# A change to a kernel

A Trainium2 kernel in raw Bass. Each change is traced through the code before it is run; then its result is given, and at the end why.

## The inputs

From the reference program:

~~~python
D_MODEL = 1024
BATCH = 1
SEQ = 512
DEPTH = 1
CHUNK = 64
Q_BLOCK = 128
SB_HEADS = 8
SB_HEAD_DIM = 64
DA_HEADS = 4
DA_HEAD_DIM = 64
SB_WIDTH = SB_HEADS * SB_HEAD_DIM
DA_WIDTH = DA_HEADS * 2 * DA_HEAD_DIM
IN_WIDTH = 3 * SB_WIDTH + 3 * DA_WIDTH
N_BRANCH = 2
ROPE_THETA = 500000.0
ROPE_DIM = DA_HEAD_DIM // 4
D_FF = ((8 * D_MODEL // 3 + 255) // 256) * 256
EPS = 1e-6
NEG_INF = -1e30
DEPTH_2 = 2
N_A_LAYERS = DEPTH_2 // 2
N_B_LAYERS = DEPTH_2 - N_A_LAYERS
CONV_WIDTH = 31
FOX_HEADS = 16
FOX_HEAD_DIM = D_MODEL // FOX_HEADS
MEM_LEN = 256
MEM_HEADS = 4
MEM_HEAD_DIM = D_MODEL // MEM_HEADS
D_FF_2 = 4 * D_MODEL
RMS_EPS = 1e-6
LN_EPS = 1e-5
_drawn_inputs = setup_inputs
def setup_inputs(seed=0):
    out = dict(first_inputs(seed))
    for name, value in second_inputs(seed + 1).items():
        if name != "x":
            out[name + "_2"] = value
    return out
def setup_inputs(seed=0):
    import zlib
    import numpy as np
    out = dict(_drawn_inputs(seed))
    spreads = {}
    factors = {'g_mix': 2.729,
     'g_q': 4.988,
     'g_k': 6.311,
     'lam_q1': 8.0,
     'lam_k2': 3.271,
     'g_sub': 5.567,
     'b_gate': 8.0,
     'g_ffn': 4.05,
     'norm_mix_g_2': 4.217,
     'norm_mem_g_2': 8.0,
     'norm_memsrc_g_2': 8.0,
     'conv_pw1_b_2': 8.0,
     'conv_dw_b_2': 5.806,
     'conv_ln_g_2': 3.746,
     'conv_ln_b_2': 8.0,
     'conv_pw2_b_2': 3.119,
     'kv_norm_g_2': 7.291,
     'norm_ff_g_2': 3.988}
    for name, (base, spread) in spreads.items():
        noise = np.random.default_rng([zlib.crc32(name.encode()), seed]).standard_normal(out[name].shape)
        drawn = base * np.exp(spread * noise) if base else spread * noise
        out[name] = __import__('jax').numpy.asarray(drawn.astype(out[name].dtype))
    for name, factor in factors.items():
        out[name] = (out[name] * factor).astype(out[name].dtype)
    return out
~~~

## The kernel

This version passes the check below. Parts that the changes do not touch are left out, as marked.

~~~python
from contextlib import ExitStack
import numpy as np
import concourse.bass as bass
from concourse import mybir
P = 128
T = 512
D = 1024
KD = D // P
QB = T // P
MEM = 256
MB = MEM // P
FF1 = 2816
# ... lines 13 to 15 left out
PAIRS = SBW // P
FOX_PAIRS = D // P
FOX_HEADS = 16
# ... lines 19 to 35 stand in the diff
LN_EPS = 1e-5
NEG = -1e30
LAMBDA_INIT = 0.2
# ... lines 39 to 49 left out
COL = {}
# ... lines 51 to 58 left out
VEC_COLS = 4 * P
def bfloat16_bits(a):
    return (np.ascontiguousarray(a, np.float32).view(np.uint32) >> 16).astype(np.uint16)
def shape_constants():
# ... lines 63 to 70 left out
    before = (row < col).astype(np.float32)
# ... lines 72 to 77 left out
        for half in (0, 8):
            cos[base + half:base + half + 8] = np.cos(ang)
            sin[base + half:base + half + 8] = np.sin(ang) if half else -np.sin(ang)
    first = np.concatenate([later, before, half_mean, cos, sin], 1)
# ... lines 82 to 148 left out
    layer, n = divmod(i, MEM_LAYER)
    return layer, n // 2, n % 2 == 0
def mem_evac(i):
    layer, n = divmod(i, MEM_LAYER)
    return (2 * layer + n // 8) * 6 + (n % 8 // 2 if n % 2 == 0 else 4)
def build(nc, A, out, stop=None):
    with ExitStack() as ctx:
        BASE = (nc.sbuf_base + 63) // 64 * 64
        def at(name, kb, shape, dt=F32):
            return nc.alloc_sbuf_tensor_at("m_" + name, shape, dt, offset=BASE + int(kb * 1024))
# ... lines 159 to 162 left out
        WH = at("w_hi", 56, [P, 2, KD, P], F32R)
        WL = at("w_lo", 64, [P, 2, KD, P], F32R)
        XN = at("x_rows", 80, [P, QB, D])
# ... lines 166 to 168 left out
        OBH = at("ob_hi", 128, [P, PAIRS, T], F32R)
        OBL = at("ob_lo", 136, [P, PAIRS, T], F32R)
        FH = at("f_hi", 80, [P, 8, T], F32R)
# ... lines 172 to 182 stand in the diff
        CV = at("conv", 80, [P, KD, T])
        UP = at("padded", 96, [P, PAD + T])
        DIAG = at("tap_diagonals", 99, [P, PE_TAPS_LAST, P])
        MROWS = at("mem_rows", 186, [P, MB, D])
        CA = at("conv_a", 186, [P, T])
# ... lines 188 to 210 left out
        MX = at("mem_cols", 168, [P, KD, MEM])
# ... lines 212 to 271 left out
        LF = at("log_f", 190, [P, 4, T])
# ... lines 273 to 279 left out
        VEC = at("vec", 202.75, [P, VEC_COLS])
# ... lines 281 to 310 left out
        sw_io = [s.sw_io0, s.sw_io1, s.sw_io2]
        mem_low = nc.dram_tensor("mem_low", (MEM_UNITS, P, D), F32, kind="Internal").ap()
        W = {n: A[n].rearrange("l (k p) n -> l p k n", p=P) for n in
# ... lines 314 to 319 left out
        def _(sp):
            U = Units()
            def load(*halves):
                n = U.take()
                if n >= 2:
                    sp.wait_ge(s.w_lo, U.count(n - 1))
                for k0, src in halves:
                    k, c = src.shape[1], src.shape[2]
                    sp.dma_start(RAW[:, n % 2, k0:k0 + k, 0:c], src).then_inc(raw_in[n % 2], 16)
            def unit(w, col, k0=0, nk=KD, width=P):
                h = nk - 4
                c = slice(col, col + width) if isinstance(col, int) else bass.ds(col, width)
                load((0, w[:, k0:k0 + 4, c]), (4, w[:, k0 + 4:k0 + 4 + h, c]))
            def x_rows(half, done):
                for b in range(QB):
                    c = slice(half * T, (half + 1) * T)
                    sp.dma_start(XN[:, b, c], A["x"][0, b * P:(b + 1) * P, c]).then_inc(done, 16)
            always = A["always"].rearrange("p (a b) -> p a b", b=P)
            sp.dma_start(CON[:, 0:1, :], always[:, 0:1, :]).then_inc(s.con_in, 16)
            x_rows(0, s.x_in)
            sp.dma_start(VEC[:, 0:P], A["vectors"][:, 0:P]).then_inc(s.vec_in, 16)
# ... lines 341 to 345 left out
            def da_turned(n, t):
                x, turned, done = ((QN, QR, s.da_qr), (KN, KR, s.da_kr))[t]
                sp.wait_ge(s.da_staged, n * 3 + (t + 1))
                for base in (0, 64):
                    for a, b in ((0, 8), (8, 0)):
                        sp.dma_start(turned[base + a:base + a + 8, :], x[base + b:base + b + 8, :]).then_inc(done, 16)
            U.take()
            sp.dma_start(RAW[:, 0, 0:4, :], w_in[:, 0:4, 0:P]).then_inc(s.raw_first, 16)
            for k in (4, 6):
                sp.dma_start(RAW[:, 0, k:k + 2, :], w_in[:, k:k + 2, 0:P]).then_inc(raw_in[0], 16)
            x_rows(1, s.x_right_in)
            sp.dma_start(CON[:, 1:4, :], always[:, 1:4, :]).then_inc(s.x_right_in, 16)
            sp.dma_start(VEC[:, P:VEC_COLS], A["vectors"][:, P:VEC_COLS]).then_inc(s.x_right_in, 16)
# ... lines 359 to 364 left out
            sp.wait_ge(s.zeroed, 2)
# ... lines 366 to 392 left out
            def mem_raw(i, dst, done):
                w = mem_source(i)
                sp.dma_start(dst[:].rearrange("p (a b) -> p a b", a=w.shape[1]), w).then_inc(done, 16)
            def split_in(i):
                if i >= 3:
                    sp.wait_ge(sw_io[i % 3], 32 * (i // 3))
                mem_raw(i, SW[i % 3], sw_io[i % 3])
            def split_out(i):
                sp.wait_ge(s.sw_lo, i + 1)
# ... lines 402 to 414 stand in the diff
                if MEM_NTH[i] > 0:
                    sp.wait_ge(s.mem_done, i - MEM_SLOT[i - 1::-1].index(w))
                mem_raw(i, MW[w], mw_in[w])
                sp.dma_start(MWL[w][:].bitcast(F32), mem_low[i]).then_inc(mw_in[w], 16)
            def ffn_unit(name, m, k0=0, nk=KD):
                splits()
                unit(W[name][0], m * P, k0, nk)
            for g0, tiles in ((0, 8), (8, 8), (16, 6)):
                for m in range(g0, g0 + tiles):
# ... lines 424 to 458 stand in the diff
                for j in range(2):
                    unit(W["conv_pw2_w_2"][0], i * (2 * P) + (2 + j) * P)
            def memory_and_mlp(layer):
                square(W["mem_wq_2"][layer])
                square(W["mem_wo_2"][layer])
                w1, w2 = W["ff_w1_2"][layer], W["ff_w2_2"][layer]
                for g in range(FF2_GROUPS):
                    with U.loop(sp, 4, 2) as i:
# ... lines 467 to 479 left out
            for b in range(QB):
                sp.wait_ge(s.y_left, b + 1)
                sp.wait_ge(s.y_right, b + 1)
                sp.dma_start(out[0, b * P:(b + 1) * P, :], YR[:, b, :]).then_inc(s.y_out, 16)
            sp.wait_ge(s.y_out, 16 * QB)
        @block.gpsimd
        def _(pool):
            finals = [KD]
            def squares(x, ready, acc, width=T, done=None, tiles=KD):
# ... lines 489 to 497 left out
                last.then_inc(s.sumsq if done is None else done, 1)
# ... lines 499 to 510 left out
            for i, t in enumerate((LATER, BEFORE, HALF_MEAN)):
                pool.dma_start(t[:], A["first"][:, i * P:(i + 1) * P]).then_inc(s.first_in, 16)
            pool.dma_start(COS[:], A["first"][:, 3 * P:3 * P + T]).then_inc(s.first_in, 16)
            pool.dma_start(SIN[:], A["first"][:, 3 * P + T:3 * P + 2 * T]).then_inc(s.first_in, 16)
# ... lines 515 to 550 left out
            squares(MX, lambda k: pool.wait_ge(s.mem_cols, k // 2 + 1), ACCM, MEM, s.mem_sumsq)
            pool.wait_ge(s.mem_rs, 1)
            for k in range(KD):
                pool.tensor_tensor(MX[:, k, :], MX[:, k, :], RSM[:], ALU.mult).then_inc(s.mem_normed, 1)
            x_squares()
            for m in range(KD):
                total = SUMS[m % 2][:]
                for j in range(1, SUM_TAPS if m < KD - 1 else SUM_TAPS_LAST):
# ... lines 559 to 562 left out
                    pool.wait_ge(s.cv_prod, m * SUM_TAPS + j + 1)
                    pool.tensor_tensor(total, PROD[0][:] if j == 1 else total, PROD[j % 4][:], ALU.add)\
                        .then_inc(s.cv_added, 1)
# ... lines 566 to 573 left out
        def _(act):
            U = Units()
            norms, tiles = [1], [0]
            def split(v, user=2):
                act.wait_ge(raw_in[v % 2], U.count(2 * (v // 2 + 1), 16))
                if v >= 2:
                    act.wait_ge(s.unit_done, U.count(v - user + 1))
                act.activation(WH[:, v % 2], RAW[:, v % 2], ACT.Copy).then_inc(s.w_hi, 1)
            def split_home(home, j):
                def f():
                    v = U.n + 2 + j
                    act.wait_ge(raw_in[v % 2], 32 * (v // 2 + 1))
                    act.wait_ge(s.unit_done, U.n)
                    act.activation(home[0][:, v % 2], RAW[:, v % 2], ACT.Copy).then_inc(s.w_hi, 1)
                return f
            def step(evac, before=(), split_done=False, user=2):
# ... lines 590 to 594 left out
                act.wait_ge(s.unit_done, U.count(n + 1))
                if evac is not None:
                    evac(GB[n % 2], bank_free[n % 2])
            def norm(eps=EPSC, dst=None, src=TR):
# ... lines 599 to 608 left out
                act.activation(dst[:], dst[:], ACT.Exp, scale=-0.5).then_inc(done, 1)
# ... lines 610 to 624 left out
            def first_high(k):
                act.wait_ge(s.x_cols, k + 1)
                act.activation(HH[:, k, :], X_BANKS[k][:], ACT.Identity,
                               scale=VEC[:, COL["g_mix"] + k:COL["g_mix"] + k + 1]).then_inc(s.xg_hi, 1)
# ... lines 629 to 657 left out
            act.activation(ST[:, 12:16], ST[:, 8:12], ACT.Exp, scale=-0.5).then_inc(s.sumsq, 1)
# ... lines 659 to 663 left out
                def f():
                    act.wait_ge(sem_in, n + 1)
                    act.activation(dst[:].rearrange("p a b -> p (a b)"), src[:], ACT.Copy).then_inc(sem_out, 1)
# ... lines 667 to 672 left out
            def sb_constants():
                act.wait_ge(s.first_in, 16 * FIRST_LOADS)
                act.activation(MINUS_FROM[:], LATER[:], ACT.Copy).then_inc(s.sb_hi, 1)
                act.activation(MINUS_ONES[:], ONES, ACT.Copy, scale=-1.0).then_inc(s.sb_hi, 1)
            def sb_split(p):
                def f():
                    act.wait_ge(s.sb_staged, p * 3 + 2)
                    if p >= 2:
                        act.wait_ge(s.sb_c, (p - 1) * 8)
                    act.activation(QH[p % 2][:], QN[:], ACT.Copy).then_inc(s.sb_hi, 1)
                    act.activation(KH[p % 2][:], KN[:], ACT.Copy).then_inc(s.sb_hi, 1)
                return f
            def sb_pieces(p, prev, more=True):
# ... lines 686 to 697 left out
                def high(e):
                    def f():
                        for g in range(3):
                            act.wait_ge(s.sb_spm, p * 8 + (4 * e + g + 2))
                            act.activation(sb_part(SPH[e], g), SP[e][g][:], ACT.Copy).then_inc(s.sb_sh, 1)
# ... lines 703 to 713 left out
            def da_pieces(n, prev):
                def roots():
# ... lines 716 to 719 left out
                    for t in range(2):
                        act.activation(RSD[t][:], RSD[t][:], ACT.Exp, scale=-0.5).then_inc(s.da_rs, 1)
                def ex(b):
                    def f():
                        w = (b + 1) * P
                        for c, dst in enumerate((P1, P2)):
                            act.wait_ge(s.da_nm, n * 8 + (2 * b + c + 1))
                            act.activation(dst[:, b % 2, 0:w], SBK[(2 * b + c) % 4][:, 0:w], ACT.Exp, scale=-1.0,
                                           bias=ST[:, 8 * b + c:8 * b + c + 1],
                                           accum_out=ST[:, 8 * b + 2 + c:8 * b + 3 + c]).then_inc(s.da_exp, 1)
# ... lines 730 to 736 left out
                def f():
                    w = (b + 1) * P
                    act.wait_ge(s.da_tr, n * 4 + (b + 1))
                    act.activation(PT[:, b % 2, 0:w], TR[:, 0:w], ACT.Copy).then_inc(s.da_pt, 1)
# ... lines 741 to 748 left out
            def root_exp():
                act.activation(ST[:, 40:44], ST[:, 36:40], ACT.Exp, scale=-0.5).then_inc(s.da_ro, 1)
# ... lines 751 to 768 left out
            first = da_pieces(0, None)
# ... lines 770 to 775 left out
            with U.loop(act, 4, 2) as i:
                for j in range(2):
# ... lines 778 to 786 left out
                    step(merged, [act.drain, sigmoids])
            def idle(units):
                with U.loop(act, units // 2, 2):
                    step(None)
                    step(None)
            last_sums([(COL["g_ffn"], HH, HL)])
            norm()
# ... lines 794 to 809 stand in the diff
                    def silu(bank, free):
                        act.wait_ge(s.ff_scaled, done + i + 1)
                        act.activation(SG[:, j, :], SG[:, j, :], ACT.Silu).then_inc(s.ff_gate, 1)
# ... lines 813 to 815 left out
                    step(silu)
# ... lines 817 to 838 left out
            def mem_high(i):
                w = MEM_SLOT[i]
                act.wait_ge(mw_in[w], 32 * (MEM_NTH[i] + 1))
                act.activation(MWH[w][:], MW[w][:], ACT.Copy).then_inc(s.sw_hi, 1)
            def mem_out(i):
                layer, q, key = mem_unit(i)
                if key:
                    act.wait_ge(s.mem_done, i + 1)
                    act.activation(KT[layer][:, q, :], SBK[3][:, 0:MEM], ACT.Copy).then_inc(s.mem_out, 1)
                elif q % 4 == 3:
                    act.wait_ge(s.mem_done, i + 1)
                    for b in range(MB):
                        act.activation(MV[layer][:, b, q // 4 * T:(q // 4 + 1) * T], SBK[1 + b][:], ACT.Copy)\
                            .then_inc(s.mem_out, 1)
            def products(m, first, last, n=SUM_TAPS, beside=0):
                at_start = isinstance(m, int) and m == 0
                if first == 0:
                    act.wait_ge(s.cv_u, m + 1)
                for j in range(first, last):
                    if j >= 4:
                        act.wait_ge(s.cv_added, m * (SUM_TAPS - 1) + max(j - 4, 1))
                    elif not at_start:
                        act.wait_ge(s.cv_added, (m - 1) * (SUM_TAPS - 1) + SUM_TAPS - 4 + j)
                    k = TAPS - beside - n + j
# ... lines 863 to 887 stand in the diff
                    c = TAP_COL + KD * (TAPS - PE_TAPS_LAST + j) + KD - 1
                    act.activation(DIAG[:, j, :], IDENT, ACT.Identity, scale=VEC[:, c:c + 1])\
                        .then_inc(s.cv_diag, 1)
            conv_steps(0)
# ... lines 892 to 906 stand in the diff
                if k >= 2:
                    act.wait_ge(s.ln_sq_used, k - 1)
                act.activation((LG, CA)[k % 2][:], CV[:, k, :], ACT.Square).then_inc(s.ln_sq, 1)
            norm(eps=EPSL, src=OB)
            for k in range(KD):
                act.wait_ge(s.ln_t, k + 1)
                if k >= 2:
                    act.wait_ge(s.ln_lo, k - 1)
                act.activation((LY, CG)[k % 2][:], H32[:, k % 2, :], ACT.Silu,
# ... lines 916 to 922 stand in the diff
                y = 16 * layer + 4 * n
                def ex(b):
                    act.wait_ge(s.me_nm, y + b + 1)
                    act.activation(MP[:, b % 2, :], SBK[b % 2][:, 0:MEM], ACT.Exp, scale=1.0 / 16,
                                   bias=ST[:, b:b + 1], accum_out=ST[:, 8 + b:9 + b]).then_inc(s.me_exp, 1)
                def pt(b):
                    act.wait_ge(s.me_tr, y + b + 1)
                    act.activation(MPT[:, b % 2, :], TR[:, 0:MEM], ACT.Copy).then_inc(s.me_pt, 1)
# ... lines 931 to 1001 left out
                    def f():
                        act.wait_ge(s.fx_staged, p * 3 + 2)
                        if not isinstance(p, int) or p > 0:
                            act.wait_ge(s.fx_s, p * 8)
                        act.activation(FQH[:], FQN[:], ACT.Copy).then_inc(s.fx_hi, 1)
                        act.activation(FKH[:], FKN[:], ACT.Copy).then_inc(s.fx_hi, 1)
# ... lines 1008 to 1010 left out
                        def f():
                            w = (x // 2 + 1) * P
                            act.wait_ge(s.fx_nm, p * 8 + (x + 1))
                            act.activation(FP[:, x % 2, 0:w], SBK[x % 4][:, 0:w], ACT.Exp, scale=-1.0,
                                           bias=ST[:, x:x + 1], accum_out=ST[:, 8 + x:9 + x]).then_inc(s.fx_exp, 1)
                        return f
                    def pt(g):
                        def f():
                            n = sum(x // 2 + 1 for x in FOX_TURNS[g])
                            act.wait_ge(s.fx_tr, p * 6 + (g + 1))
                            act.activation(fox_pt(FOX_TURNS[g][0], 0, n), TR[:, 0:n * P], ACT.Copy).then_inc(s.fx_pt, 1)
# ... lines 1022 to 1039 left out
            for b in range(QB):
                act.activation(YR[:, b, T:D], SBK[b][:], ACT.Copy, scale=ST[:, 44 + b:45 + b]).then_inc(s.y_right, 1)
            assert U.n == TOTAL, (U.n, TOTAL)
        @block.vector
        def _(dve):
# ... lines 1045 to 1051 left out
                def f():
                    v = U.n + 2 + j
                    dve.wait_ge(s.w_hi, v + 1)
                    dve.tensor_tensor(home[1][:, v % 2], RAW[:, v % 2], home[0][:, v % 2].bitcast(F32), ALU.subtract)\
                        .then_inc(s.w_lo, 1)
                return f
            def step(evac, before=(), between=(), bank=None, split_done=False):
# ... lines 1059 to 1061 left out
                if evac is not None:
                    dve.wait_ge(s.unit_done, U.count(n + 1))
# ... lines 1064 to 1071 left out
            def scaled(dst, scale=None, done=None, ready=None):
# ... lines 1073 to 1148 left out
                def f():
                    for i, (full, hi, lo) in enumerate(((QN, QH, QL), (KN, KH, KL))):
                        dve.wait_ge(s.sb_hi, p * 2 + (i + 3))
                        dve.tensor_tensor(lo[p % 2][:], full[:], hi[p % 2][:].bitcast(F32), ALU.subtract)\
                            .then_inc(s.sb_cur, 1)
                return f
            def sb_pieces(p, prev, more=True):
                def softplus(e):
                    def f():
                        dve.wait_ge(s.sb_l, p * 2 + (e + 1))
                        for g in range(3):
                            dve.scalar_tensor_tensor(out=SP[e][g][:], in0=sb_bank(e, g), scalar=0.0,
                                                     in1=sb_part(T1[e], g), op0=ALU.max, op1=ALU.add)\
                                .then_inc(s.sb_sp, 1)
                    return f
                def low(e):
                    def f():
                        for g in range(3):
                            dve.wait_ge(s.sb_sh, p * 6 + (3 * e + g + 1))
                            dve.tensor_tensor(SPL[e][g][:], SP[e][g][:], sb_part(SPH[e], g).bitcast(F32),
                                              ALU.subtract).then_inc(s.sb_sl, 1)
# ... lines 1170 to 1208 left out
            def da_pieces(n, prev, more=True):
                def normal(t):
                    def f():
                        dve.wait_ge(s.da_rs, n * 2 + (t + 1))
                        dve.tensor_tensor((Q, K)[t][:], (QN, KN)[t][:], RSD[t][:], ALU.mult).then_inc(s.da_cur, 1)
                        dve.drain()
                    return f
                def mx(b):
                    def f():
                        w = (b + 1) * P
                        for c in range(2):
                            z = SBK[(2 * b + c) % 4][:, 0:w]
                            dve.wait_ge(s.da_s, n * 8 + (2 * b + c + 1))
                            dve.tensor_tensor_reduce(out=z, in0=z, in1=NEG_CHUNK[:, T - w:T], scale=-0.125,
                                                     scalar=-LOWEST, op0=ALU.add, op1=ALU.min,
                                                     accum_out=ST[:, 8 * b + c:8 * b + c + 1]).then_inc(s.da_nm, 1)
                    return f
                def cm(b):
                    def f():
# ... lines 1228 to 1235 left out
                        dve.scalar_tensor_tensor(out=out, in0=a, scalar=r[:, 0:1], in1=c,
                                                 op0=ALU.mult, op1=ALU.subtract).then_inc(s.da_p, 1)
# ... lines 1238 to 1249 left out
            def staged(qn, kn, vn, sem, turned, scale=None):
# ... lines 1251 to 1253 left out
                return [scaled(qn[:], scale, sem), scaled(kn[:], None, sem), scaled(vn[:], None, sem, ready)]
# ... lines 1255 to 1306 left out
            def to_stream(final=True, bias=None, gains=(), pieces=None, ahead=False, third=None):
# ... lines 1308 to 1322 left out
                with U.loop(dve, 2 if ahead else 4, 2) as i:
                    for j in range(2):
                        m = i * 2 + (4 + j if ahead else j)
                        step(residual(m, final, bias, gains, base), pieces(m) if pieces else ())
                        gained(m, gains, base)
            to_stream(gains=[(COL["g_ffn"], HH, HL)])
            normed()
# ... lines 1330 to 1338 stand in the diff
            def memory_low(k, layer):
# ... lines 1340 to 1346 stand in the diff
                    j = i % 2
                    def hidden(bank, free):
                        f = F[:, j, :]
# ... lines 1350 to 1355 left out
                        dve.tensor_tensor(FL[:, i, :], f, FH[:, i, :].bitcast(F32), ALU.subtract).then_inc(s.ff_lo, 1)
# ... lines 1357 to 1372 left out
            DVE_TAPS = TAPS - SUM_TAPS
# ... lines 1374 to 1390 left out
            def tile_done(m, n):
                x = CV[:, m, :]
                dve.wait_ge(s.cv_tap, DVE_TAPS * m + n)
                dve.wait_ge(s.cv_added, m * (SUM_TAPS - 1) + (SUM_TAPS if m < KD - 1 else SUM_TAPS_LAST) - 1)
# ... lines 1395 to 1399 left out
                    dve.wait_ge(s.cv_pe, 1)
                    last = dve.tensor_tensor(x, GB[0][:], x, ALU.add)
# ... lines 1402 to 1408 stand in the diff
                    dve.scalar_tensor_tensor(out=up, in0=CA[:], scalar=span(VEC[:], m + COL["conv_pw1_b_2"], 1),
                                             in1=CG[:], op0=ALU.add, op1=ALU.mult).then_inc(s.cv_u, 1)
                    dve.drain()
                def chunk(j):
                    def f():
                        if prev is None:
                            return
                        taps(prev, cut[j], cut[j + 1])
# ... lines 1417 to 1431 stand in the diff
                conv_steps(m, m - 1)
            taps(KD - 1, 0, TAPS - PE_TAPS_LAST - SUM_TAPS_LAST)
            tile_done(KD - 1, TAPS - PE_TAPS_LAST - SUM_TAPS_LAST)
            dve.wait_ge(s.ln_mean, 1)
            for k in range(KD):
                dve.tensor_tensor(CV[:, k, :], CV[:, k, :], TR[:], ALU.subtract).then_inc(s.ln_c, 1)
# ... lines 1438 to 1447 left out
            for j in range(2):
# ... lines 1449 to 1452 left out
                dve.tensor_tensor(WLM[:, j], RAW[:, v % 2], WHM[:, j].bitcast(F32), ALU.subtract).then_inc(s.w_lo, 1)
# ... lines 1454 to 1462 left out
            def memory_pieces(layer, n):
# ... lines 1464 to 1476 left out
                def ol():
                    for t, bank in enumerate((OB, SBK[2])):
                        dve.wait_ge(s.me_oh, 8 * layer + 2 * n + t + 1)
                        dve.tensor_tensor(OL[:, 2 * n + t, :], bank[:], OH[:, 2 * n + t, :].bitcast(F32),
                                          ALU.subtract).then_inc(s.me_out, 1)
# ... lines 1482 to 1528 left out
            for layer in range(2):
# ... lines 1530 to 1554 left out
                def forget_parts():
                    dve.wait_ge(s.fg, 6)
                    rest, high_rows, high = LF[:, 0, :], LF[:, 1, :], LF[:, 3, :].bitcast(F32R)
# ... lines 1558 to 1566 left out
                def fox_current(p):
                    def f():
                        for i, (full, hi, lo) in enumerate(((FQN, FQH, FQL), (FKN, FKH, FKL))):
                            dve.wait_ge(s.fx_hi, p * 2 + (i + 1))
                            dve.tensor_tensor(lo[:], full[:], hi[:].bitcast(F32), ALU.subtract).then_inc(s.fx_cur, 1)
# ... lines 1572 to 1580 left out
                        def f():
                            w = (x // 2 + 1) * P
                            dve.wait_ge(s.fx_s, p * 8 + (x + 1))
                            z = SBK[x % 4][:, 0:w]
                            dve.tensor_tensor_reduce(out=z, in0=z, in1=NEG_CAUSAL[:, T - w:T], scale=-1.0,
                                                     scalar=-LOWEST, op0=ALU.add, op1=ALU.min,
                                                     accum_out=ST[:, x:x + 1]).then_inc(s.fx_nm, 1)
                        return f
                    def nr(x):
                        def f():
                            probs = FP[:, x % 2, 0:(x // 2 + 1) * P]
                            dve.wait_ge(s.fx_exp, p * 8 + (x + 1))
                            dve.reciprocal(ST[:, 24 + x:25 + x], ST[:, 8 + x:9 + x])
                            dve.drain()
                            dve.tensor_scalar(probs, probs, ST[:, 24 + x:25 + x], None, ALU.mult).then_inc(s.fx_p, 1)
# ... lines 1596 to 1621 left out
        def _(pe):
# ... lines 1623 to 1626 left out
            def unit(terms, ready=None, hooks=None, n=T, spare=None, weights=(WH, WL)):
                u = U.take()
                r, bank = u % 2, GB[u % 2]
                high, low = weights
# ... lines 1631 to 1671 left out
                def f():
                    pe.wait_ge(s.x_right_in, 16 * (QB + 2))
                    if k >= 6:
                        pe.wait_ge(s.x_final, k - 5)
                    x_columns(k)
# ... lines 1677 to 1695 left out
                def f():
                    pe.wait_ge(sem_in, need)
                    for b in range(QB):
                        last = turn(dst[:, b * P:(b + 1) * P], src[:, b * P:(b + 1) * P])
                    last.then_inc(sem_out, 1)
                return f
            def turned_o(src, sem_in, need, sem_out, dst=TR):
                def f():
                    pe.wait_ge(sem_in, need)
                    for b in range(QB):
                        last = turn(dst[:, b * P:(b + 1) * P], src[:, b, :])
                    last.then_inc(sem_out, 1)
# ... lines 1708 to 1744 left out
                    def f():
                        pe.wait_ge(s.sb_cur, p * 2 + 2)
                        if p > 0:
                            pe.wait_ge(s.sb_sum, (p - 1) * 6 + (2 if i == 0 else 6))
                        if i == 3:
                            pe.wait_ge(s.sb_z, p * 8 + 4)
                        scores(Z_ORDER[i])
# ... lines 1752 to 1785 left out
                def f():
                    pe.wait_ge(s.da_pt, n * 4 + (b + 1))
                    if b == 0 and (not isinstance(n, int) or n > 0):
                        pe.wait_ge(s.da_on, n)
                    for j in range(b + 1):
                        last = pe.matmul(OB[:, b * P:(b + 1) * P], PT[:, b % 2, j * P:(j + 1) * P], V[:, j, :],
                                         start=(j == 0), stop=(j == b))
                    last.then_inc(s.da_av, 1)
# ... lines 1794 to 1805 left out
                    def f():
                        pe.wait_ge(s.da_sq, n * 2 + (t + 1))
                        if t == 0 and isinstance(n, int) and n == 0:
                            pe.wait_ge(s.sb_sum, PAIRS * 6)
                        pe.matmul(SBK[t][:], HALF_MEAN[:], SQD[:, t, :], start=True, stop=True).then_inc(s.da_ms, 1)
# ... lines 1811 to 1856 left out
                def f():
                    pe.wait_ge(s.y_gained, k + 1)
                    if k == 4:
                        pe.wait_ge(s.y_copied, QB)
                    for b in range(QB):
                        last = turn(SBK[b][:, k % 4 * P:(k % 4 + 1) * P], YG[:, k, b * P:(b + 1) * P])
                    last.then_inc(s.y_turned, 1)
# ... lines 1864 to 1876 left out
            def square_behind(hi, lo, sem, base, hooks, early, home, spare, spare_free=None):
# ... lines 1878 to 1900 left out
                for u in three:
                    for k in range(early, KD):
                        last = product(u, k)
                    last.then_inc(s.unit_done, 1)
# ... lines 1905 to 1908 left out
            def square_paired(hi, lo, sem):
# ... lines 1910 to 1913 left out
                for k in range(KD):
                    pe.wait_ge(sem, k + 1)
                    for u in both:
# ... lines 1917 to 1920 left out
                        if k == KD - 1:
                            last.then_inc(s.unit_done, 1)
# ... lines 1923 to 1929 left out
            for tiles1 in (8, 8, 6):
# ... lines 1931 to 1937 left out
                if done == 0:
                    pe.wait_ge(s.mem_in, 16)
                    for k in range(KD // 2):
                        for i in range(2):
                            for b in range(MB):
                                last = turn(SBK[k][:, i * MEM + b * P:i * MEM + (b + 1) * P],
# ... lines 1944 to 1947 left out
                    mean_of(ACCM, s.mem_ms)
                square(FH, FL, s.ff_lo, done, tiles1)
                done += tiles1
# ... lines 1951 to 1957 stand in the diff
                high, low = (x[w][:].rearrange("p (a b) -> p a b", b=P if key else T) for x in (MWH, MWL))
                if key:
# ... lines 1960 to 1968 stand in the diff
                    for j in range(2):
# ... lines 1970 to 1978 stand in the diff
                pe.wait_ge(s.cv_tile, m + 1)
                first, last = isinstance(m, int) and m == 0, isinstance(m, int) and m == KD - 1
                return pe.matmul(TR[:], MEAN, pick(CV, m), start=first, stop=last)
            def last_taps():
                pe.wait_ge(s.cv_u, KD)
                pe.wait_ge(s.cv_diag, PE_TAPS_LAST)
                for j in range(PE_TAPS_LAST):
                    k = TAPS - PE_TAPS_LAST + j
                    mm = pe.matmul(GB[0][:], DIAG[:, j, :], UP[:, k:k + T], start=(j == 0), stop=(j == PE_TAPS_LAST - 1))
                mm.then_inc(s.cv_pe, 1)
            def conv_units(m):
                if m == 0:
# ... lines 1991 to 2000 stand in the diff
            for m in range(1, KD):
                conv_units(m)
            for i in range(MEM_TAIL, MEM_TAIL + 2):
                mem_product(i)
            conv_mean(KD - 2)
            last_taps()
            for i in range(MEM_TAIL + 2, MEM_TAIL + 4):
# ... lines 2008 to 2016 left out
            pe.wait_ge(s.mem_out, mem_evac(MEM_UNITS - 1) + 2)
# ... lines 2018 to 2031 left out
                    def f():
                        pe.wait_ge(s.me_p, y + b + 1)
                        if y + b > 0:
                            pe.wait_ge(s.me_pt, y + b)
                        for j in range(MB):
                            last = turn(TR[:, j * P:(j + 1) * P], MP[:, b % 2, j * P:(j + 1) * P])
                        last.then_inc(s.me_tr, 1)
# ... lines 2039 to 2077 left out
            for layer in range(2):
# ... lines 2079 to 2096 left out
                def fox_hooks(p, prev):
# ... lines 2098 to 2133 left out
                    def av(half):
                        def f():
                            pe.wait_ge(s.fx_pt, p * 6 + (2, 6)[half])
# ... lines 2137 to 2185 left out
~~~

## The check

Each version is built for the chip and then run in the instruction-level simulator with its race detector on. The run must end, and the outputs must be finite and agree with the reference within bounds. A version can fail by a data race, a semaphore race, a deadlock, NaN or inf, wrong values, a read of memory that it has not written, or a refusal by the build. The simulator fills memory that was never written with NaN and refuses most reads of bytes that still belong to an earlier tile.

## Change 1, to the kernel above

~~~diff
--- before.py
+++ after.py
@@ -19,17 +19,16 @@
 MEM_HEADS = 4
 TAPS = 31
 SUM_TAPS = 13
-SUM_TAPS_LAST = 8
+SUM_TAPS_LAST = 10
 PAD = TAPS - 1
 MEM_UNITS = 32
 MEM_LAYER = MEM_UNITS // 2
-MEM_SPLIT_FIRST = 4
+MEM_SPLIT_AT = (4, 6, 8, 10, 12, 14) + tuple(range(16, 24)) + tuple(range(24, 40, 2)) + tuple(range(40, 48)) + (48, 50)
 MEM_TILES = ((0, 4),) + tuple((3 * m + 1, 3 * m + 4) for m in range(1, KD))
 MEM_TAIL = MEM_TILES[-1][1]
-MEM_TURN = 5
-MEM_SLOT = [i % 4 for i in range(MEM_UNITS - 3)] + [2, 3, 4]
+MEM_SLOT = [i % 3 for i in range(MEM_UNITS - 2)] + [3, 4]
 MEM_NTH = [MEM_SLOT[:i].count(MEM_SLOT[i]) for i in range(MEM_UNITS)]
-PE_TAPS_LAST = 9
+PE_TAPS_LAST = 3
 FIRST_LOADS = 13
 LOWEST = -3e38
 EPS = 1e-6
@@ -172,11 +171,11 @@
         FL = at("f_lo", 96, [P, 8, T], F32R)
         SG = at("f_gate", 112, [P, 2, T])
         F = at("f_full", 116, [P, 2, T])
-        MNH = at("mn_hi", 72, [P, KD, MEM], F32R)
+        MNH = [at(f"mn_hi{i}", kb, [P, KD, MEM], F32R) for i, kb in enumerate((72, 207))]
         MNL = [at(f"mn_lo{i}", kb, [P, KD, MEM], F32R) for i, kb in enumerate((112, 104))]
-        MW = [at(f"mem_w{i}", kb, [P, D]) for i, kb in enumerate((128, 136, 207, 190, 16))]
-        MWH = [at(f"mem_w_high{i}", kb, [P, D], F32R) for i, kb in enumerate((128, 136, 207, 190, 16))]
-        MWL = [at(f"mem_w_low{i}", kb, [P, D], F32R) for i, kb in enumerate((132, 140, 211, 215, 20))]
+        MW = [at(f"mem_w{i}", kb, [P, D]) for i, kb in enumerate((128, 136, 190, 16, 32))]
+        MWH = [at(f"mem_w_high{i}", kb, [P, D], F32R) for i, kb in enumerate((128, 136, 190, 16, 32))]
+        MWL = [at(f"mem_w_low{i}", kb, [P, D], F32R) for i, kb in enumerate((132, 140, 215, 20, 36))]
         SW = [at(f"mem_raw{i}", 144 + 4 * i, [P, D]) for i in range(3)]
         SWL = [at(f"mem_raw_lo{i}", 144 + 4 * i, [P, D], F32R) for i in range(3)]
         SWH = [at(f"mem_raw_hi{i}", 156 + 4 * i, [P, D], F32R) for i in range(2)]
@@ -402,13 +401,14 @@
                 sp.dma_start(mem_low[i], SWL[i % 3][:].bitcast(F32)).then_inc(sw_io[i % 3], 16)
             ffn = U.n
             split_at = {}
-            for i in range(MEM_UNITS):
-                split_at.setdefault(ffn + MEM_SPLIT_FIRST + 2 * i + 1, []).append(lambda i=i: split_in(i))
-                split_at.setdefault(ffn + MEM_SPLIT_FIRST + 2 * i + 6, []).append(lambda i=i: split_out(i))
+            for i, n in enumerate(MEM_SPLIT_AT):
+                split_at.setdefault(ffn + n + 5, []).append(lambda i=i: split_out(i))
+            for i, n in enumerate(MEM_SPLIT_AT):
+                split_at.setdefault(ffn + n + 3, []).append(lambda i=i: split_in(i))
             def splits():
+                if U.n == ffn + MEM_SPLIT_AT[0] + 3:
+                    sp.wait_ge(s.unit_done, ffn)
                 for f in split_at.pop(U.n, ()):
-                    if U.n == ffn + MEM_SPLIT_FIRST + 1:
-                        sp.wait_ge(s.unit_done, ffn)
                     f()
             def mem_load(i):
                 w = MEM_SLOT[i]
@@ -424,35 +424,28 @@
                     ffn_unit("w_ffn_gate", m)
                     ffn_unit("w_ffn_up", m)
                 if g0 == 16:
-                    for i in range(2):
+                    assert not split_at
+                    for i in range(3):
+                        sp.wait_ge(sw_io[i], 32 * ((MEM_UNITS - 1 - i) // 3 + 1))
+                    for i in range(3):
                         mem_load(i)
                 for m in range(KD):
                     ffn_unit("w_ffn_down", m, g0, tiles)
-            def conv_loads(m):
-                for half in (0, D):
-                    splits()
-                    unit(W["conv_pw1_w_2"][0], m * P + half)
+            def conv_loads(m, freed=()):
+                for half in range(2):
+                    if m < KD:
+                        unit(W["conv_pw1_w_2"][0], m * P + half * D)
+                    else:
+                        unit(W["conv_pw2_w_2"][0], half * P)
+                    for i in freed[:1] if half == 0 else freed[1:]:
+                        mem_load(i + 3)
             conv_loads(0)
-            sp.wait_ge(s.unit_done, U.n - 2)
-            mem_load(2)
             conv_loads(1)
-            while split_at:
-                for f in split_at.pop(min(split_at)):
-                    f()
-            for i in range(3):
-                sp.wait_ge(sw_io[i], 32 * ((MEM_UNITS - 1 - i) // 3 + 1))
-            mem_load(3)
-            for m in range(2, KD):
-                for i in range(*MEM_TILES[m - 2]):
-                    mem_load(i + 4)
-                conv_loads(m)
-            conv_done = U.n
-            for i in range(*MEM_TILES[KD - 2]):
-                mem_load(i + 4)
-            for j in range(2):
-                unit(W["conv_pw2_w_2"][0], j * P)
-            for i in range(MEM_TILES[-1][0] + 4, MEM_UNITS):
-                if MEM_SLOT[i] == 4:
+            conv_done = U.n + 2 * (KD - 2)
+            for m in range(2, KD + 1):
+                conv_loads(m, range(*MEM_TILES[m - 2]))
+            for i in (25, 26, 27, 30, 31, 28, 29):
+                if i == 30:
                     sp.wait_ge(s.unit_done, conv_done)
                 mem_load(i)
             with U.loop(sp, 3, 2) as i:
@@ -794,16 +787,16 @@
             done = 0
             ffn = U.n
             def split_high():
-                i, odd = divmod(U.n - 1 - ffn - MEM_SPLIT_FIRST, 2)
-                if odd or not 0 <= i < MEM_UNITS:
+                if U.n - 1 - ffn not in MEM_SPLIT_AT:
                     return
+                i = MEM_SPLIT_AT.index(U.n - 1 - ffn)
                 act.wait_ge(sw_io[i % 3], 32 * (i // 3) + 16)
                 if i >= 2:
                     act.wait_ge(s.sw_lo, i - 1)
                 act.activation(SWH[i % 2][:], SW[i % 3][:], ACT.Copy).then_inc(s.sw_hi, 1)
             def memory_high(k, layer):
                 c = COL["norm_memsrc_g_2"] + KD * layer + k
-                act.activation(MNH[:, k, :], MX[:, k, :], ACT.Identity, scale=VEC[:, c:c + 1]).then_inc(s.mn, 1)
+                act.activation(MNH[layer][:, k, :], MX[:, k, :], ACT.Identity, scale=VEC[:, c:c + 1]).then_inc(s.mn, 1)
             for tiles1 in (8, 8, 6):
                 for i in range(tiles1):
                     j = i % 2
@@ -863,25 +856,29 @@
                     act.activation(PROD[j % 4][:], UP[:, k:k + T], ACT.Identity,
                                    scale=span(VEC[:], m + (TAP_COL + KD * k), 1)).then_inc(s.cv_prod, 1)
             def conv_steps(m):
+                first, last = MEM_TILES[m]
                 if m == 0:
                     norm()
                 else:
                     products(m - 1, 0, SUM_TAPS // 2)
-                    mem_out(MEM_TILES[m - 1][1] - 1)
-                if m == MEM_TURN:
-                    act.wait_ge(s.mem_done, MEM_LAYER)
-                    for k in range(KD):
-                        memory_high(k, 1)
+                    mem_out(first - 1)
+                mem_high(first)
                 step(None)
-                for i in range(*MEM_TILES[m]):
+                for i in range(first + 1, min(last, first + 3)):
                     mem_high(i)
+                mem_out(first)
                 if m > 0:
                     products(m - 1, SUM_TAPS // 2, SUM_TAPS)
+                if 1 <= m <= 4:
+                    for k in range(2 * m - 2, 2 * m):
+                        memory_high(k, 1)
                 step(None)
                 act.wait_ge(s.cv_g, m + 1)
                 act.activation(CG[:], CG[:], ACT.Sigmoid, bias=span(VEC[:], m + (COL["conv_pw1_b_2"] + KD), 1))\
                     .then_inc(s.cv_sig, 1)
-                for i in range(MEM_TILES[m][0], MEM_TILES[m][1] - 1):
+                for i in range(first + 3, last):
+                    mem_high(i)
+                for i in range(first + 1, last - 1):
                     mem_out(i)
             def last_diagonals():
                 for j in range(PE_TAPS_LAST):
@@ -892,15 +889,20 @@
             last_diagonals()
             for m in range(1, KD):
                 conv_steps(m)
-            for i in range(MEM_TAIL, MEM_TAIL + 3):
-                mem_high(i)
-            mem_out(MEM_TAIL - 1)
-            products(KD - 1, 0, SUM_TAPS_LAST // 2, SUM_TAPS_LAST, PE_TAPS_LAST)
-            mem_high(MEM_TAIL + 3)
-            products(KD - 1, SUM_TAPS_LAST // 2, SUM_TAPS_LAST, SUM_TAPS_LAST, PE_TAPS_LAST)
-            for i in range(MEM_TAIL, MEM_TAIL + 4):
-                mem_out(i)
-            for i in range(MEM_TAIL + 4, MEM_UNITS):
+            last = SUM_TAPS_LAST, PE_TAPS_LAST
+            products(KD - 1, 0, 4, *last)
+            mem_high(25)
+            mem_high(26)
+            mem_out(24)
+            products(KD - 1, 4, 7, *last)
+            mem_high(27)
+            products(KD - 1, 7, SUM_TAPS_LAST, *last)
+            mem_out(25)
+            mem_out(26)
+            mem_high(28)
+            mem_out(27)
+            mem_out(28)
+            for i in range(29, MEM_UNITS):
                 mem_high(i)
             for k in range(KD):
                 act.wait_ge(s.ln_c, k + 1)
@@ -916,7 +918,7 @@
                                bias=VEC[:, COL["conv_ln_b_2"] + k:COL["conv_ln_b_2"] + k + 1]).then_inc(s.ln_y, 1)
                 act.drain()
                 act.activation(OH[:, k, :], (LY, CG)[k % 2][:], ACT.Copy).then_inc(s.ln_hi, 1)
-            for i in range(MEM_TAIL + 4, MEM_UNITS):
+            for i in range(29, MEM_UNITS):
                 mem_out(i)
             last_sums([(COL["norm_mem_g_2"], HH, HL)], conv=True)
             def memory_pieces(layer, n):
@@ -1330,9 +1332,9 @@
             done = 0
             ffn = U.n
             def split_low():
-                i, odd = divmod(U.n - 2 - ffn - MEM_SPLIT_FIRST, 2)
-                if odd or not 0 <= i < MEM_UNITS:
+                if U.n - 2 - ffn not in MEM_SPLIT_AT:
                     return
+                i = MEM_SPLIT_AT.index(U.n - 2 - ffn)
                 dve.wait_ge(s.sw_hi, i + 1)
                 dve.tensor_tensor(SWL[i % 3][:], SW[i % 3][:], SWH[i % 2][:].bitcast(F32), ALU.subtract)\
                     .then_inc(s.sw_lo, 1)
@@ -1340,7 +1342,7 @@
                 c = COL["norm_memsrc_g_2"] + KD * layer + k
                 dve.wait_ge(s.mn, KD * layer + k + 1)
                 dve.scalar_tensor_tensor(out=MNL[layer][:, k, :], in0=MX[:, k, :], scalar=VEC[:, c:c + 1],
-                                         in1=MNH[:, k, :].bitcast(F32), op0=ALU.mult, op1=ALU.subtract)\
+                                         in1=MNH[layer][:, k, :].bitcast(F32), op0=ALU.mult, op1=ALU.subtract)\
                     .then_inc(s.mn_lo, 1)
             for tiles1 in (8, 8, 6):
                 for i in range(tiles1):
@@ -1402,7 +1404,7 @@
                 last.then_inc(s.cv_tile, 1)
                 dve.drain()
             def conv_steps(m, prev):
-                cut = [0, 8, 13, DVE_TAPS]
+                cut = [0, 9, DVE_TAPS]
                 def gated():
                     up = UP[:, PAD:PAD + T]
                     dve.wait_ge(s.cv_sig, m + 1)
@@ -1417,15 +1419,14 @@
                     return f
                 if prev is None:
                     normed()
-                step(scaled(CA[:]), [chunk(0)] + ([memory_lows] if m == MEM_TURN else []))
+                step(scaled(CA[:]), [chunk(0)])
+                if 1 <= m <= 4:
+                    for k in range(2 * m - 2, 2 * m):
+                        memory_low(k, 1)
                 step(scaled(CG[:], None, s.cv_g), [chunk(1)])
-                chunk(2)()
+                gated()
                 if prev is not None:
                     tile_done(prev, DVE_TAPS)
-                gated()
-            def memory_lows():
-                for k in range(KD):
-                    memory_low(k, 1)
             conv_steps(0, None)
             conv_steps(1, 0)
             for m in range(2, KD):
@@ -1951,7 +1952,7 @@
             def mem_product(i):
                 layer, q, key = mem_unit(i)
                 w = MEM_SLOT[i]
-                low_mn = MNL[layer]
+                high_mn, low_mn = MNH[layer], MNL[layer]
                 if i % MEM_LAYER == 0:
                     pe.wait_ge(s.mn_lo, KD * (layer + 1))
                 pe.wait_ge(s.sw_hi, MEM_UNITS + i + 1)
@@ -1960,9 +1961,9 @@
                     if i >= 2:
                         pe.wait_ge(s.mem_out, mem_evac(i - 2) + 1)
                     for k in range(KD):
-                        for a, b in ((high, MNH), (high, low_mn), (low, MNH)):
+                        for a, b in ((high, high_mn), (high, low_mn), (low, high_mn)):
                             last = pe.matmul(SBK[3][:, 0:MEM], a[:, k, :], b[:, k, :],
-                                             start=(k == 0 and a is high and b is MNH), stop=(k == KD - 1 and a is low))
+                                             start=(k == 0 and a is high and b is high_mn), stop=(k == KD - 1 and a is low))
                 else:
                     if q % 4 == 0 and i >= 8:
                         pe.wait_ge(s.mem_out, mem_evac(i - 2) + 2)
@@ -1970,9 +1971,9 @@
                         k = 2 * (q % 4) + j
                         for t in range(MB):
                             c = slice(t * P, (t + 1) * P)
-                            for a, b in ((MNH, high), (MNH, low), (low_mn, high)):
+                            for a, b in ((high_mn, high), (high_mn, low), (low_mn, high)):
                                 last = pe.matmul(SBK[1 + t][:], a[:, k, c], b[:, j, :],
-                                                 start=(k == 0 and a is MNH and b is high),
+                                                 start=(k == 0 and a is high_mn and b is high),
                                                  stop=(k == KD - 1 and a is low_mn))
                 last.then_inc(s.mem_done, 1)
             def conv_mean(m):
@@ -1991,10 +1992,12 @@
                     first_unit(HH, HL, hook=3)
                 else:
                     full(HH, HL)
+                first, last = MEM_TILES[m]
+                mem_product(first)
                 full(HH, HL)
-                for i in range(*MEM_TILES[m]):
+                for i in range(first + 1, last):
                     mem_product(i)
-                    if m >= 2 and i == MEM_TILES[m][0]:
+                    if m >= 2 and i == first + 1:
                         conv_mean(m - 2)
             conv_units(0)
             pe.wait_ge(s.rs, norms[0])
~~~

### Trace

**Step 1. Hunks in order.**
- Constants: `SUM_TAPS_LAST` 8→10, `PE_TAPS_LAST` 9→3, split times become `MEM_SPLIT_AT`, and `MEM_SLOT` becomes i%3 for 30 units plus [3, 4].
- Buffers: a second `MNH` at 207. MW slots lose 207/211 and gain 32/36, so old slots 3 and 4 become 2 and 3.
- SP: new split keys, `mem_load(0..2)` inside the FFN, and new interleaving and tail order for the loads.
- ACT: `split_high` lookup, layer-indexed `memory_high`, reordered `conv_steps` and tail.
- DVE: `split_low` lookup, `memory_low` two tiles at a time for m=1..4, `cut=[0,9,18]`, `gated()` before `tile_done`.
- PE: `high_mn`, and `mem_product(first)` placed between the two conv units.

**Step 2. Split schedule.** The tuple has 6+8+8+8+2 = 32 entries, equal to MEM_UNITS. The FFN has 24+24+20 = 68 units. The largest key is 50+5 = 55. The third group's gate/up units call `splits()` at 48..59, so `assert not split_at` holds.

Slot reuse: `split_in(i)` waits for 32*(i//3), which needs out(i-3) issued earlier. In a dense run n(i-3)=n-3, so that out sits at key n+2 and the in at n+3. In stride-2 runs the margin is larger. The final waits are 352, 352 and 320, for 11, 11 and 10 units at 32 each. They match.

Could the later `split_in` block ACT? ACT runs the high part at unit n, while SP issues the load before unit n+3. Reaching that needs `w_lo` for unit n (finished two units ahead), and out(i') with n'=n-2, whose low part is at DVE unit n-1. Neither needs ACT's unit n, so there is no cycle. `SWH` reuse waits on sw_lo ≥ i-1, which is DVE unit n-1 in a dense run. That is also earlier.

**Step 3. Are the hooks called for odd n?** The odd entries are 17, 19, 21, 23 and 41, 43, 45, 47, all in down phases. Low parts 23 and 47 fall on DVE units 24 and 48, which are gate units. The calls to `split_high` and `split_low` are left out. The old `if odd` return shows calls that arrive with odd values, but does not show every unit. This stays open; a missed call would deadlock.

**Step 4. Earlier slot 2.** `mem_load(2)` now writes 190–194 and 215–219 during the third FFN group. `MROWS` spans 186–194. PE turns it under `if done == 0`, before the first group's down units. SP at unit 60 has passed w_lo waits behind many later unit_done values, so that read is over. CA at 186 ends at 188, and LF at 190 belongs to the later forget part. Other owners of 190 and 215 during the FFN are in left-out lines; nothing printed conflicts.

**Step 5. MNH[1].** The tile is 8*256*4 = 8 KiB, 207–215, exactly the old slot 2 pair. Nothing of the new MW overlaps it. Its first write is at conv m=1, after FFN unit_done. The old load into those bytes waited for no more than that. Tile k of layer 1 is written by `memory_high(k, 1)` for k=0..7 over m=1..4. `memory_low` waits mn ≥ 8+k+1, and product 16, first in m=5, waits mn_lo ≥ 16. All writers come first.

MNL[1] at 104–112 overlays the end of FL. FL's last reader is an FFN down unit, complete by m=1. DIAG now ends at 100.5.

Does DVE's new wait form a cycle? ACT reaches `memory_high` after step 2m, `mem_out(first)` and the previous products. Those need PE's unit 2m and first product, and Pool's adds, whose buffer reuse depends on earlier tiles. DVE has already split unit 2m+2. No cycle appears.

**Step 6. Memory loads, first trips.** PE order: unit 0, product 0, unit 1, products 1, 2, 3. SP loads unit 4 and then 3. Unit 4 waits for unit 2's w_lo, produced in DVE step 0, and load 3 waits for mem_done ≥ 1. ACT does high 0, step 0, high 1, high 2, out 0, step 1, high 3. Load 3 is available by then.

Loads 4, 5, 6 follow unit 5 (w_lo of unit 3, step 1) and need mem_done 2, 3, 4. Product 3 needs only high 3. ACT's out 3 then high 4 fits.

Middle, m=2: load 7 follows unit 6 and needs product 4; high 7 comes before step 4. Loads 8 and 9 need products 5 and 6, both in m=1. This works.

Outs run 0, 1, 2, 3, 4, … in increasing order, as `mem_evac` assumes. Product 9 waits for out 7, issued as `mem_out(first)` in that m.

**Step 7. Tail.** Load 25 needs mem_done 23, 26 needs 24, 27 needs 25. `conv_done` is four units plus 12, so 16 conv units, correct before loads 30 and 31. Load 28 needs 26 and load 29 needs 27.

ACT: high 25, 26, out 24, high 27, outs 25, 26, high 28, outs 27, 28, high 29..31. Product 26 needs out 24, and product 28 needs out 26 and high 28; each precedes. Product 27 sits behind `last_taps`, which needs cv_u 8 and three diagonals, both already issued. No deadlock follows.

Slots 3 and 4 take 16–24 and 32–40 after conv_done. Slot 3 repeats an old location. The owner of 32–40 is in left-out lines, presumably the operand beside it; that is not closed by a printed line.

**Step 8. Convolution taps.** Last tile: DVE taps 0..17, ACT k=18+j for j=0..9, giving 18..27, and PE 28..30. That is all 31 once. Pool makes 9 adds, and `tile_done` waits 84+9 = 93. The ranges 0–4, 4–7, 7–10 cover ten products.

**Step 9. UP overwritten before `tile_done`.** Formerly `tile_done` awaited all Pool adds before `gated()` rewrote the single UP. Can ACT still be reading the old tile? `gated` opens with `dve.wait_ge(s.cv_sig, m + 1)`. ACT issues that sigmoid after `products(m - 1, SUM_TAPS // 2, SUM_TAPS)`. The Trainium skill describes ScalarE as strict FIFO, and the increment fires on the sigmoid's completion, so the reads precede it. DVE's own taps 0..17 are issued before `gated` in both chunks, ahead of the `cv_g` increment that the sigmoid waits for. CV and SUMS are untouched by `gated`. Closed.

`conv_mean(m-2)` waits for cv_tile m-1, whose `tile_done` ends DVE's m-1 iteration; PE asks for it in m, so the delay is harmless.

**Step 10. PSUM.** Keys use SBK[3] and values SBK[1..2]. Moved products keep their mem_out waits, so each bank is evacuated before a new start. The start flags compare against `high_mn`, the same object used in the loop, so exactly the first matmul of each group starts.

**Step 11. Weighing.** No fault is found in the printed lines. The residual risks are hook calls at gate units 24 and 48 (deadlock) and unseen owners of 190, 215 and 32–40 (race or wrong values). The riskiest visible access, UP's earlier rewrite, is closed by the cv_sig wait. The forecast is a pass.

Verdict before the run: it passes the check (chance of passing: 77 in 100).

### Result

The version failed with a data race.

~~~text
RaceCondition: Single-core race (core 0)
WRITE(m_tap_product0_98) without proper synchronization with prior op READ(m_tap_product0_98) which is Pool instruction #171, but this WRITE is only synchronized with Pool instructions through #168.
Prior Instruction I-2121 :  PL TensorTensor wait:S[cv_prod]>=13 out=[dt.float32@m_tap_sum0_102_set:[[512, 128], [1, 512]]] in=[dt.float32@m_tap_sum0_102_set:[[512, 128], [1, 512]], dt.float32@m_tap_product0_98_set:[[512, 128], [1, 512]]] op=AluOpType.add  update:S[cv_added]++1
Current Instruction I-3921 : ACT Activation wait:S[cv_added]>=9 out=[dt.float32@m_tap_product0_98_set:[[512, 128], [1, 512]]] in=[dt.float32@m_padded_93_set+18:[[542, 128], [1, 512]], 0, dt.float32@m_vec_214_set+401:[[512, 128], [1, 1]], 0] func=ActivationFunctionType.Identity  update:S[cv_prod]++1
~~~

## Trying a fix

ACT's I-3921 reads `UP` at 18 and waits `cv_added` >= 9: `products` with m=1, j=0, writing `PROD[0]`. Pool's I-2121, #171, waits `cv_prod` >= 13: tile 0's add j=12, which also reads `PROD[0]` and makes `cv_added` 12. Reuse within `PROD[j % 4]` restarts at each tile, so j=0 needs add 12; j=1..3 need 9, 10, 11. The formula gives 9, 10, 11, 12, so only j=0 is short. Formerly `wait_ge(s.cv_u, m + 1)` hid this: `gated()` followed `tile_done(prev, DVE_TAPS)`, which waits for all 12 adds. The change put `gated()` first. The writer must wait for the previous tile's last add itself; mending the count keeps the new order. The j >= 4 waits already name the right add, in the tail too.

~~~diff
--- before.py
+++ after.py
@@ -852,5 +852,5 @@
                         act.wait_ge(s.cv_added, m * (SUM_TAPS - 1) + max(j - 4, 1))
                     elif not at_start:
-                        act.wait_ge(s.cv_added, (m - 1) * (SUM_TAPS - 1) + SUM_TAPS - 4 + j)
+                        act.wait_ge(s.cv_added, m * (SUM_TAPS - 1))
                     k = TAPS - beside - n + j
                     act.activation(PROD[j % 4][:], UP[:, k:k + T], ACT.Identity,
~~~

For m=1 the wait becomes 12, and for m=7 it becomes 84, so every last read of `PROD[0]` precedes its rewrite. The old j=3 wait already demanded the same count, and those adds need only products issued earlier and the `tile_done` two tiles back, so no cycle is expected. `SUMS` reuse still follows `tile_done` two tiles back. The main risk is a second fault hidden so far, chiefly unseen owners of 190, 215 or 32 to 40. Chance of passing: 80 in 100.

The patched version passed the check.

The run confirms the cause and the cure; the patched version was not run on a chip. `PROD[0]` now waits for the previous tile's last add, and j=1..3, queued behind j=0, gain no further order. `gated()` stays early, and only the overlap that raced is given up. The forecast's "those adds need only products issued earlier" rests partly on left-out lines 559 to 562. No other printed place needs mending.

## Why change 1 failed

When a ring slot is written again, the write must be ordered after that slot's last reader, directly or through other waits, and the offset used for j < 4 supplied this for three slots of four. The line stands unchanged in the passing kernel, where the missing order came through `cv_u`, incremented only after the previous tile was done.

The skill's architecture page calls unsynchronised access by independent engines a real hazard. A chip is exposed too: the write may overtake Pool's last add. Whether timing would let it is not run.

The trace in hindsight. Step 9 went wrong. It noticed that "Formerly `tile_done` awaited all Pool adds before `gated()` rewrote the single UP", then asked only whether UP's readers were safe and closed with "CV and SUMS are untouched by `gated`". It assumed that the lost order mattered only for buffers that `gated` writes, and did not follow the semaphore that `gated()` increments to the next `products`, which writes `PROD`.

Step 5 passed by the same place with "Pool's adds, whose buffer reuse depends on earlier tiles", without counting the reuse. Step 8 counted only the last tile's products. Step 11 then called `UP`'s earlier rewrite the riskiest visible access, though the access to `PROD` that raced stands in printed lines too. Step 3's possible deadlock over missed hooks did not occur: the patched version keeps those hooks and passes.

To carry over. When a change moves a semaphore increment ahead of a wait, list every wait on that semaphore and recheck each access that was ordered through it: those that follow the wait on the same engine, and those on other engines that depend on them. For a ring of four slots and 13 products, compute the last reader of each slot rather than trusting a linear offset.
